# A change to a kernel

A Trainium2 kernel in raw Bass. Each change is traced through the code before it is run; then its result is given, and at the end why.

## The inputs

From the reference program:

~~~python
D_MODEL = 1024
BATCH = 1
SEQ = 256
DEPTH = 2
HEAD_DIM = 64
BLOCK = 128
A_HEADS = 8
A_KV_HEADS = 2
WINDOW = 128
B_HEADS = 8
FOX_BIAS_INIT = 3.0
C_HEADS = 8
IDX_HEADS = 4
IDX_DIM = 64
DSA_TOPK_MAX = 256
D_HEADS = 8
MLA_Q_RANK = 256
MLA_KV_RANK = 128
MLA_NOPE = 64
MLA_ROPE = 32
MLA_V = 64
ROPE_THETA = 10000.0
N_EXPERTS = 16
N_GROUPS = 4
EXPERTS_PER_GROUP = N_EXPERTS // N_GROUPS
TOPK_GROUPS = 1
TOPK_EXPERTS = 2
D_FF_EXPERT = 512
LN_EPS = 1e-5
RMS_EPS = 1e-6
ALPHA = (2 * DEPTH) ** 0.25
BETA = (8 * DEPTH) ** -0.25
N_EVEN = (DEPTH + 1) // 2
N_ODD = DEPTH // 2
MIX_WIDTH = A_HEADS * HEAD_DIM + B_HEADS * HEAD_DIM
EVEN_SIZES = (A_HEADS * HEAD_DIM, A_KV_HEADS * HEAD_DIM, A_KV_HEADS * HEAD_DIM,
              B_HEADS * HEAD_DIM, B_HEADS * HEAD_DIM, B_HEADS * HEAD_DIM, B_HEADS)
EVEN_VALUE_SLOTS = (2, 5)
ODD_VALUE_SLOTS = (2,)
N_SUB = 3
HALF_STEP = 0.5
D_FF = 2816
CONV_WIDTH = 4
EPS = 1e-6
LRU_WIDTH = D_MODEL
LRU_HEADS = 8
LRU_C = 8.0
def setup_inputs(seed=0):
    out = dict(first_inputs(seed))
    for name, value in second_inputs(seed + 1).items():
        if name != "x":
            out[name + "_2"] = value
    return out
def setup_inputs(seed=0):
    import zlib
    import numpy as np
    out = dict(_drawn_inputs(seed))
    spreads = {}
    factors = {'even_b_f': 40.008,
     'even_sinks': 2.713,
     'odd_q_norm': 8.0,
     'odd_kv_norm': 8.0,
     'lru_ba_2': 8.0,
     'lru_bx_2': 8.0,
     'ssd_conv_b_2': 3.327,
     'ssd_d_2': 3.231,
     'mlstm_conv_b_2': 2.97,
     'mlstm_norm_g_2': 2.886,
     'mlstm_skip_2': 4.309}
    for name, (base, spread) in spreads.items():
        noise = np.random.default_rng([zlib.crc32(name.encode()), seed]).standard_normal(out[name].shape)
        drawn = base * np.exp(spread * noise) if base else spread * noise
        out[name] = jnp.asarray(drawn.astype(out[name].dtype))
    for name, factor in factors.items():
        out[name] = (out[name] * factor).astype(out[name].dtype)
    return out
~~~

## The kernel

This version passes the check below. Parts that the changes do not touch are left out, as marked.

~~~python
from contextlib import ExitStack
import numpy as np
import concourse.bass as bass
from concourse import mybir
ALU = mybir.AluOpType
ACT = mybir.ActivationFunctionType
F32 = mybir.dt.float32
F32R = mybir.dt.float32r
AX = mybir.AxisListType
P = 128
T = 256
TT = T // P
D = 1024
KD = D // P
HD = 64
# ... lines 16 to 20 left out
CH = FG // P
NE, DFE = 16, 512
DFF = 2816
MOE_G = 2 * NE
FFN_G = DFF // FG
# ... lines 26 to 37 stand in the diff
    return [m for m, x in enumerate(MOD_POINTS) if x == (i, at)]
# ... lines 39 to 58 left out
C_ID, C_NEGW, C_NEGC, C_CAUS, C_TRIT, C_BD, C_COS, C_SIN, C_TIE, NCONST = np.cumsum(
# ... lines 60 to 64 left out
        self.name, self.kind, self.n, self.u, self.cb, self.ub, self.v2, self.me = name, kind, n, u, cb, ub, v2, me
        self.layer = self.i = self.sub = self.items = self.hs = self.sb = 0
        self.end, self.ln, self.scaled_by_pool = n, 0, False
        self.wb = self.we = self.pb = self.forget_used = 0
        self.pieces, self.used, self.n_proj, self.before = [], [], 0, None
class Head:
    def __init__(self, kind, h, scale, at, q, k, v):
        self.kind, self.h, self.scale, self.at, self.q, self.k, self.v = kind, h, scale, at, q, k, v
GROUPS = {"even": [("window", 0), ("window", 2), ("window", 4), ("window", 6),
# ... lines 74 to 81 left out
    for kind, first in GROUPS[name]:
# ... lines 83 to 135 left out
    items, plan = [], []
    def project(r, w, spans=None):
        src = w.rearrange("(k p) n -> p k n", p=P)
        for lo, hi in spans or [(lo, min(lo + PW, w.shape[1])) for lo in range(0, w.shape[1], PW)]:
# ... lines 140 to 142 left out
        r.n_proj = len(r.pieces)
# ... lines 144 to 191 left out
        r.ln = norms
        if r.kind in ("even", "moe", "odd"):
# ... lines 194 to 196 left out
    for r, after in zip(work, work[1:]):
        after.before = r
    for r, after in zip(plan, plan[1:]):
        r.scaled_by_pool = r.kind in ("even", "moe", "odd") and after.kind in ("even", "moe", "odd")
    return items, plan, v2
def program(nc, a, out):
    items, plan, v2_end = make_plan(a)
    with ExitStack() as ctx:
        sems = {}
        def S(name):
            if name not in sems:
                sems[name] = ctx.enter_context(nc.semaphore(name))
            return sems[name]
# ... lines 210 to 212 left out
        X = sb("X", [P, TT, D])
        XN = sb("XN", [P, TT, D])
        XT = sb("XT", [P, KD, T])
        ROWB = sb("ROWB", [P, 2, D])
        CON = sb("CON", [P, NCONST])
        COL = sb("COL", [P, ROW_TILES * P])
        MOD = sb("MOD", [P, 2, 72])
# ... lines 220 to 222 left out
        RW = sb("RW", [P, KD, NE])
        WF = sb("WF", [P, KD, 8])
        RB = sb("RB", [P, NE])
        SINK = sb("SINK", [P, 8])
        SSDD = sb("SSDD", [P, 8])
        MARKS = sb("MARKS", [1, 128])
        BF = sb("BF", [16, 8])
        WQKV = sb("WQKV", [P, 3, 16, 4])
        WGT = sb("WGT", [P, 4, 2, 8, 4])
        ST = sb("ST", [P, 192])
        NAR = 16192
        WGH, WGL = (sb(n, [P, 2, 2 * KD * P], F32R) for n in ("WGH", "WGL"))
        XTB = sb("XTB", [P, 2, KD, T], F32R)
        XTH, XTL = XTB[:, 0, :, :], XTB[:, 1, :, :]
        with nc.sbuf_tensor("AR", [P, NAR], F32) as AR:
            pass
        WDH, WDL = (sb(n, [P, 2, D], F32R) for n in ("WDH", "WDL"))
        W3H, W3L = (sb(n, [P, PIECE], F32R) for n in ("W3H", "W3L"))
        HTH, HTL = (sb(n, [P, 2, 512], F32R) for n in ("HTH", "HTL"))
# ... lines 242 to 246 left out
        PS = ctx.enter_context(nc.psum_tensor("PS", [P, 8, 512], F32))
        PSY = PS[:, 0:4, :].rearrange("p (t h) n -> p t (h n)", t=TT)
# ... lines 249 to 264 left out
            def c(self, ins):
                self.n += 1
                ins.then_inc(S(self.name), 1)
                self.e.wait_ge(S(self.name), self.n)
# ... lines 269 to 279 left out
        SPW = carve(A1 + 2 * T, 6, T)
# ... lines 281 to 300 left out
        XNF = XN[:, :, :].rearrange("p t d -> p (t d)")
# ... lines 302 to 330 left out
        GA = carve(0, 8, T)
# ... lines 332 to 346 left out
        ACD = carve(11784 + 4096, 64)
        H2_RS = carve(11784 + 2048, 2, T)
        G4 = XNF[:, 0:1536].rearrange("p (k c e) -> p k c e", c=4, e=8)
        K4 = XNF[:, 1536:1792].rearrange("p (k i c) -> p k i c", i=4, c=4)
# ... lines 351 to 361 left out
        SPX = [XN[0:4, 1, i * T:(i + 1) * T] for i in range(4)] + [EM[0:4, 0:T], PM[0:4, 0:T]]
# ... lines 363 to 384 left out
        BLK = [(0, P), (P, MW)]
# ... lines 386 to 392 stand in the diff
                roots += [(r.name, 0), (r.name, 1)]
# ... lines 394 to 401 stand in the diff
        HYB_TILES = [k for lo, hi in HYB_SPANS for k in range(lo // P, -(-hi // P))]
        TILE_OF = {r.name: [(p, j) for p in range(r.n_proj) for j in range(-(-r.pieces[p][3] // P))]
# ... lines 404 to 411 left out
        for n, it in enumerate(items):
# ... lines 413 to 415 left out
            LANDS.append(in_slot[n % SLOTS])
# ... lines 417 to 422 stand in the diff
            if k == KD:
# ... lines 424 to 426 left out
            hi, lo = (W[:, b, 0:k * w].rearrange("p (k w) -> p k w", k=k) for W in (WGH, WGL))
# ... lines 428 to 465 left out
        def _(sp):
# ... lines 467 to 520 left out
            for r in plan:
# ... lines 522 to 525 left out
                else:
# ... lines 527 to 536 stand in the diff
                pool.dma_start(dst, src, allow_slow_non_contiguous=True).then_inc(S(name), 16)
# ... lines 538 to 540 left out
            ld(BF[0:16, 2:3], a["ssd_a_log_2"].rearrange("a h -> h a"), "small_load")
# ... lines 542 to 561 stand in the diff
                src = a[name].rearrange(f"{' '.join(names)} -> ({' '.join(names)})").rearrange("(r c) -> r c", c=P)
                done = 0
                while done < n:
                    t, q = divmod(at + done, P)
                    m = min(n - done, P - q)
# ... lines 567 to 573 stand in the diff
            gmul(K4, K4, bc(WQKV[:, 0, :, :].unsqueeze(2), (P, 16, 4, 4)), ALU.mult).then_inc(S("fold"), 1)
            pool.wait_ge(S("fold"), 2)
            gmul(G4[:, :, 0:2, :], G4[:, :, 0:2, :], G4[:, :, 2:4, :], ALU.add).then_inc(S("fold"), 1)
# ... lines 577 to 587 left out
            for n, r in enumerate(plan):
# ... lines 589 to 641 left out
# ... lines 642 to 648 stand in the diff
# ... lines 649 to 664 left out
        def _(pe):
            mm = nc.tensor.matmul
            def columns():
                pe.wait_ge(S("con_load"), 16)
                pe.wait_ge(S("rows_load"), 16 * N_ROWS[0])
                for t in range(ROW_TILES):
                    m = min(P, NROWS - t * P)
                    nc.tensor.transpose(PS[:, 4 + t, 0:m], ROWS_IN[0:m, t * P:(t + 1) * P], ID[0:m, 0:m])\
                      .then_inc(S("cols_ps"), 1)
# ... lines 674 to 687 left out
            def out_piece(r, p, k0, split):
# ... lines 689 to 710 stand in the diff
                    pe.wait_ge(S("piece_lo"), r.pb + p + 1)
                    _, hi, lo = piece(r, p)
# ... lines 713 to 800 left out
            def forget_gates(r):
# ... lines 802 to 805 left out
                ins.then_inc(S("w_used"), 1)
            def even(r):
# ... lines 808 to 815 stand in the diff
# ... lines 816 to 863 left out
            def hidden_layer(r, beside):
                turn = MOD_TURNS.get(r.name)
                def gate_up(j):
# ... lines 867 to 870 left out
                    for m in range(2):
                        for k in range(KD):
# ... lines 873 to 875 left out
                            for q, (w_, x_) in enumerate(((WGH, XTH), (WGH, XTL), (WGL, XTH))):
# ... lines 877 to 907 stand in the diff
                    pe.wait_ge(S("mod_out"), turn)
# ... lines 909 to 914 stand in the diff
# ... lines 915 to 917 left out
            def moe(r):
                base, units, picks = N_PIECE * r.me, N_UNIT * r.me, (NE - DENSE) * r.me
                turn = MOD_TURNS[r.name]
# ... lines 921 to 1086 left out
                def slot_read(i):
                    if i == 2:
# ... lines 1089 to 1095 stand in the diff
                                 start=k == 0, stop=k == KD - 1)
# ... lines 1097 to 1139 left out
                scattered(NE - 2)
# ... lines 1141 to 1146 stand in the diff
            def mod(r):
# ... lines 1148 to 1330 left out
        BN = ST[:, 0:24].rearrange("p (t h s) -> p t h s", t=TT, h=2)
        MV = ST[:, 24:28].rearrange("p (t s) -> p t s", t=TT)
        EPSC, SD, RSTD, SSQ = ST[:, 28:30], ST[:, 30:32], ST[:, 32:34], ST[:, 34:36]
# ... lines 1334 to 1346 left out
        ENM = ST[:, 152:160].rearrange("p (t h) -> p t h", t=TT)
# ... lines 1348 to 1353 stand in the diff
            L = Lane(act, "act")
            c = L.c
            count = {"var": 0, "xres": 0, "sp": 0, "tile": 0, "ssq": 0}
            f = nc.scalar.activation
            def root_of_variance(eps):
# ... lines 1359 to 1364 stand in the diff
                    count["xres"] += 1
# ... lines 1366 to 1373 stand in the diff
                f(e, a_, ACT.Exp, scale=-1.0).then_inc(S("sp_e"), 1)
            def trn_out(r, u, mod=False, norm=False):
                for k in range(KD):
                    act.wait_ge(S("xt_ps"), 4 * u + k // 2 + 1)
                    src = PS[:, 4 + k // 2, (k % 2) * T:(k % 2 + 1) * T]
                    if mod:
                        i = r.layer * 3 + r.sub
                        f(XT[:, k, :], src, ACT.Identity, scale=MODA[:, i, k:k + 1],
                          bias=MOD[:, r.layer, r.sub * 24 + k:r.sub * 24 + k + 1]).then_inc(S("xt"), 1)
                    elif norm and r is not plan[0]:
                        n = {"moe0": 0, "odd": 1, "moe1": 2}[r.name] * KD + k
                        f(XT[:, k, :], src, ACT.Identity, scale=col("ln_g", n), bias=col("ln_b", n))\
                            .then_inc(S("xt"), 1)
                    else:
# ... lines 1388 to 1395 stand in the diff
                n = r.pieces[p][0]
                act.wait_ge(S(f"w_land{n % SLOTS}"), LANDS[n])
                if p >= 2:
                    act.wait_ge(S("w_used"), r.used[p - 2])
# ... lines 1400 to 1406 stand in the diff
                if r.kind == "moe":
                    expert_high(r, 0)
                    expert_high(r, 1)
                elif r.items:
                    split_high(r, 0, True)
                else:
                    high(r, 0)
                    high(r, 1)
# ... lines 1415 to 1468 left out
                              accum_out=SM[:, b, t:t + 1]).then_inc(S("p"), 1)
# ... lines 1470 to 1477 stand in the diff
                      PS[:, 4 * (i % 2):4 * (i % 2) + 4, :].rearrange("p (t h) n -> p t (h n)", t=TT)[:, :, 0:PW],
                      ACT.Copy).then_inc(S("tm_even"), 1)
# ... lines 1480 to 1490 stand in the diff
                    for p in range(3 * i, 3 * i + 3):
                        high(r, p + 2)
                    act.wait_ge(S("w_used"), r.used[3 * i + 2])
# ... lines 1494 to 1515 left out
                f(DKV.rearrange("p t h d -> p t (h d)"),
                  PS[:, 0:4, :].rearrange("p (t h) n -> p t (h n)", t=TT), ACT.Copy).then_inc(S("dqkv"), 1)
                attention(r, units_of("odd"))
                trn_out(r, r.u + 1)
# ... lines 1520 to 1526 stand in the diff
                q = TURN * MOD_TURNS[r.name] + m
                turn, k = q // TURN, q % TURN
                if q >= 2:
                    act.wait_ge(S("mod_acc"), q - 1)
                src = a["ada_w_2"][turn // 9, k * P:(k + 1) * P, AW * (turn % 9):AW * (turn % 9 + 1)]
                act.dma_start(ADW[:, q % 2, :], src).then_inc(S(f"mod_land{q % 2}"), 16)
# ... lines 1533 to 1545 left out
            def split_high(r, j, gate_up):
# ... lines 1547 to 1559 left out
                else:
# ... lines 1561 to 1563 left out
                    f(WDH[:, b, :], dn, ACT.Copy).then_inc(S("hi_dn"), 1)
            def hidden_start(r):
                split_high(r, 1, True)
# ... lines 1567 to 1578 stand in the diff
# ... lines 1579 to 1583 left out
                    if exists(r, j, 1):
# ... lines 1585 to 1592 stand in the diff
                    expert_high(r, PIECE_AT[i, what, h] + 4)
# ... lines 1594 to 1645 left out
# ... lines 1646 to 1652 stand in the diff
# ... lines 1653 to 1696 left out
                for i in range(PACK, NE):
# ... lines 1698 to 1705 left out
# ... lines 1706 to 1720 stand in the diff
                pass
            def tap(r, f_, raw, banks, dst, w, b, n, i):
                act.wait_ge(S("w_used"), r.wb + f_ + 1)
# ... lines 1724 to 1809 left out
            def mlstm(r):
# ... lines 1811 to 1851 left out
                for p in range(r.n_proj, len(r.pieces)):
                    high(r, p + 2)
# ... lines 1854 to 1860 stand in the diff
                final()
        @block.vector
        def _(dve):
# ... lines 1864 to 1866 left out
            count, marks = {"sp": 0}, [0]
            def mark():
                marks[0] += 1
                return V.memset(MARKS[0:1, marks[0]:marks[0] + 1], 0.0)
            def ts(out_, in_, s1, s2=None, o1=ALU.mult, o2=None):
                return V.tensor_scalar(out_, in_, s1, s2, o1, o2) if o2 is not None else \
                    V.tensor_scalar(out_, in_, s1, s2, o1)
            def tt(out_, x_, y_, op=ALU.mult):
                return V.tensor_tensor(out_, x_, y_, op)
            def stt(out_, x_, s, y_, o1, o2):
                return V.scalar_tensor_tensor(out=out_, in0=x_, scalar=s, in1=y_, op0=o1, op1=o2)
            def inverse(rstd, sd, name, what):
                dve.wait_ge(S("sd"), ROOT_AT[name, what])
                c(V.reciprocal(rstd, sd))
# ... lines 1881 to 1900 left out
            def low(r, p):
                if p >= len(r.pieces):
                    return
                dve.wait_ge(S("piece_hi"), r.pb + p + 1)
                raw, hi, lo = piece(r, p)
                tt(lo, raw, hi.bitcast(F32), ALU.subtract).then_inc(S("piece_lo"), 1)
            def first_low(r, m):
                if r.kind == "moe":
                    expert_low(r, m)
                elif r.items:
                    split_low(r, m, True)
                else:
                    low(r, m)
            def expert_low(r, p):
# ... lines 1915 to 1917 left out
                raw, hi, lo = expert_piece(r, p)
                tt(lo, raw, hi.bitcast(F32), ALU.subtract).then_inc(S("m_lo"), 1)
            def split_tiles(n, k0, src):
                V.tensor_copy(XTH[:, k0:k0 + 2, :], src).then_inc(S("x_high"), 1)
                dve.wait_ge(S("x_high"), n + 1)
                tt(XTL[:, k0:k0 + 2, :], src, XTH[:, k0:k0 + 2, :].bitcast(F32), ALU.subtract).then_inc(S("x_low"), 1)
# ... lines 1924 to 1961 stand in the diff
                mark().then_inc(S("diag"), 1)
            def residual_gate(r):
                dve.wait_ge(S("row"), r.v2 + 1)
                for t in range(TT):
                    if t == 0:
                        dve.wait_ge(S("y0"), work.index(r) + 1)
                    else:
# ... lines 1969 to 1974 stand in the diff
# ... lines 1975 to 2019 left out
            def columns():
                for t in range(ROW_TILES):
                    m = min(P, NROWS - t * P)
                    dve.wait_ge(S("cols_ps"), t + 1)
                    V.tensor_copy(COL[:, t * P:t * P + m], PS[:, 4 + t, 0:m]).then_inc(S("cols"), 1)
                dve.wait_ge(S("cols"), ROW_TILES)
                mark().then_inc(S("cols_done"), 1)
            def even(r):
                dve.wait_ge(S("x_load"), 32)
                for t in range(TT):
                    mark().then_inc(S(f"xn{t}"), 1)
# ... lines 2031 to 2061 stand in the diff
                residual_norm(r)
            def rope(dst1, dst2, x1, x2, cos, sin, s4):
                for s_, (x_, y_) in zip(s4, ((x1, cos), (x2, sin), (x1, sin), (x2, cos))):
                    c(tt(s_, x_, y_))
# ... lines 2066 to 2073 stand in the diff
                V.memset(QK[96:P, :, :], 0.0)
# ... lines 2075 to 2129 left out
            def route(r):
                v = [RT[:, k, :].rearrange("p (t e) -> p t e", t=TT) for k in range(12)]
                aff, sel, one1, one2, tmp, w = v[0], v[1], v[2], v[3], v[4], v[5]
# ... lines 2133 to 2139 stand in the diff
                    c(tt(RP[:, :, :, k], q[:, :, :, i], q[:, :, :, j], ALU.add))
# ... lines 2141 to 2152 left out
                c(V.tensor_reduce(m, w, AX.X, ALU.add))
# ... lines 2154 to 2160 stand in the diff
                c(tt(CMP, bc(KEY.unsqueeze(1), (P, 15, 15)), bc(KEY.unsqueeze(2), (P, 15, 15)), ALU.is_gt))
# ... lines 2162 to 2194 left out
            def mod_out(turn, src):
                w = AW // P
                dve.wait_ge(S("mod_ps"), turn + 1)
                tt(MOD[:, turn // 9, w * (turn % 9):w * (turn % 9 + 1)], src, col("ada_b_2", w * turn, w), ALU.add)\
                    .then_inc(S("mod_out"), 1)
            def hidden_layer(r):
                turn = MOD_TURNS.get(r.name)
                def hidden(j):
# ... lines 2203 to 2209 left out
                    if j >= 2:
                        dve.wait_ge(S("w_used"), r.wb + j - 1)
# ... lines 2212 to 2223 stand in the diff
                    if exists(r, j, 1):
# ... lines 2225 to 2233 left out
            def moe(r):
                base, units, picks = N_PIECE * r.me, N_UNIT * r.me, (NE - DENSE) * r.me
                turn = MOD_TURNS[r.name]
                def after(i, what, h):
                    expert_low(r, PIECE_AT[i, what, h] + 4)
# ... lines 2239 to 2291 left out
                    ins.then_inc(S("m_s"), 1)
# ... lines 2293 to 2300 stand in the diff
                    expert_low(r, p)
# ... lines 2302 to 2388 left out
            def modulation(r):
                subs = MOD_SUBS[r.name]
                dve.wait_ge(S("mod_out"), 3 * (subs[-1] + 1))
                for i in subs:
                    l, s = divmod(i, 3)
                    c(stt(MODA[:, i, :], MOD[:, l, 24 * s + 8:24 * s + 16], 1.0, col("norm_g_2", 8 * i, 8),
                          ALU.add, ALU.mult))
                    c(ts(MODG[:, i, :], MOD[:, l, 24 * s + 16:24 * s + 24], 1.0, 1.0 if s == 1 else 0.5,
                         ALU.add, ALU.mult))
# ... lines 2398 to 2513 left out
            def mlstm(r):
# ... lines 2515 to 2597 left out
                for q in range(1, 4):
# ... lines 2599 to 2612 stand in the diff
            dve.wait_ge(S("con_load"), 16)
# ... lines 2614 to 2617 left out
            if FINAL:
                final()
# ... lines 2620 to 2626 stand in the diff
# ... lines 2627 to 2635 left out
~~~

## The check

Each version is built for the chip and then run in the instruction-level simulator with its race detector on. The run must end, and the outputs must be finite and agree with the reference within bounds. A version can fail by a data race, a semaphore race, a deadlock, NaN or inf, wrong values, a read of memory that it has not written, or a refusal by the build. The simulator fills memory that was never written with NaN and refuses most reads of bytes that still belong to an earlier tile.

## Change 1, to the kernel above

~~~diff
--- before.py
+++ after.py
@@ -26,12 +26,13 @@
 TURN = 8
 AW = D
 MOD_TURNS = {"moe0": 0, "moe1": 3, "ffn00": 6, "ffn01": 10, "ffn10": 14}
-MOD_SUBS = {"moe1": (0, 1), "ffn00": (2,), "ffn01": (3,), "ffn10": (4, 5)}
+MOD_SUBS = {"moe1": (0,), "ffn00": (1, 2), "ffn01": (3,), "ffn10": (4,), "mlstm": (5,)}
+LAST_TURN = {"moe0": 2, "moe1": 5, "ffn00": 9, "ffn01": 13, "ffn10": 17}
 DENSE = 4
 PACK = 8
 PIECE = 2048
 N_PIECE = 6 * NE
-MOD_SLOTS = (2, 5, 8)
+MOD_SLOTS = (2, 5)
 MOD_POINTS = [(1, at) for at in range(6)] + [(2, 0), (2, 1)] + [(3, at) for at in range(6)] + [(4, 4)] * 2 + \
     [(5, 4)] * 2 + [(i, at) for i in (6, 7) for at in (1, 4, 4)]
 def mod_at(i, at):
@@ -386,7 +387,7 @@
         roots = []
         for r in plan:
             if r.kind in ("ffn", "hyb", "mlstm"):
-                roots.append((r.name, "begin"))
+                roots += [(r.name, f"begin{t}") for t in range(TT)]
             if r.name == "odd":
                 roots.append((r.name, "q"))
             if r.name == "hyb":
@@ -394,8 +395,8 @@
             if r.name == "mlstm":
                 roots += [(r.name, h) for h in range(4)]
             if r.kind in ("even", "odd", "moe"):
-                roots.append((r.name, "ln"))
-        roots.append(("final", "begin"))
+                roots += [(r.name, f"ln{t}") for t in range(TT)]
+        roots += [("final", f"begin{t}") for t in range(TT)]
         ROOT_AT = {x: n + 1 for n, x in enumerate(roots)}
         work = [r for r in plan if r.kind != "mod"]
         AFTER = {r.name: after for r, after in zip(work, work[1:])}
@@ -417,6 +418,8 @@
             GU_LANDS.append(gu_slot[n % SLOTS])
         def exists(r, j, ahead):
             return j + ahead < CH * r.items
+        def early(r):
+            return bool(r.before and r.before.items) and (r.items > 0 or len(r.pieces) % 2 == 0)
         def piece(r, p):
             n, width, c, w, k = r.pieces[p]
             b = (p + len(r.pieces)) % 2
@@ -527,10 +530,11 @@
                     for n in range(r.n, r.end):
                         freed(n - SLOTS)
                         load(n % SLOTS, items[n])
-            sp.wait_ge(S("final"), 1)
-            sp.dma_start(out[0].rearrange("(t p) d -> p t d", p=P), XN[:, :, :]).then_inc(S("stored"), 16)
-            sp.wait_ge(S("stored"), 16)
-        N_SMALL, N_ROWS, N_FOLD = 30, [0], 10
+            for t in range(TT):
+                sp.wait_ge(S("final"), t + 1)
+                sp.dma_start(out[0][t * P:(t + 1) * P, :], XN[:, t, :]).then_inc(S("stored"), 16)
+            sp.wait_ge(S("stored"), 16 * TT)
+        N_SMALL, N_LATER, N_ROWS, N_FOLD = 7, 23, [0], 10
         @block.gpsimd
         def _(pool):
             def ld(dst, src, name):
@@ -542,20 +546,6 @@
             ld(BF[0:4, 3:4], a["mlstm_b_gates_2"][:, 0:4].rearrange("a h -> h a"), "small_load")
             ld(BF[0:4, 4:5], a["mlstm_b_gates_2"][:, 4:8].rearrange("a h -> h a"), "small_load")
             ld(SINK[:, :], a["even_sinks"][0].partition_broadcast(P), "small_load")
-            ld(RB[:, :], a["router_b"].partition_broadcast(P), "small_load")
-            ld(RW[:, :, :], a["router_w"].rearrange("(k p) e -> p k e", p=P), "small_load")
-            for half in range(2):
-                ld(SSDD[64 * half:64 * half + 64, :],
-                   a["ssd_d_2"][0].rearrange("(t h) -> h t", h=2)[half].partition_broadcast(64), "small_load")
-            for i, w in enumerate(("mlstm_wq_2", "mlstm_wk_2", "mlstm_wv_2")):
-                ld(WQKV[:, i, :, :], a[w][0].rearrange("(t n) i o -> (n i) t o", t=16), "small_load")
-            for i in range(4):
-                for w in range(3):
-                    ld(G4[i::4, 16 * w:16 * w + 16, :, :].rearrange("n k c e -> n k (c e)"),
-                       a["mlstm_w_gates_2"][0][2048 * w:2048 * (w + 1), :].rearrange("(t n c) e -> n t (c e)", n=32, c=4),
-                       "small_load")
-                ld(K4[i::4, :, :, :].rearrange("n k i c -> n k (i c)"),
-                   a["mlstm_wk_2"][0].rearrange("(t n) i o -> n t (i o)", n=32), "small_load")
             for name, (at, n) in ROWS.items():
                 shape = a[name].shape
                 names = "abcde"[:len(shape)]
@@ -567,7 +557,22 @@
                     ld(ROWS_IN[q:q + m, t * P:(t + 1) * P], src[done:done + m, :], "rows_load")
                     N_ROWS[0] += 1
                     done += m
-            pool.wait_ge(S("small_load"), 16 * N_SMALL)
+            pool.wait_ge(S("piece_hi"), 3)
+            ld(RB[:, :], a["router_b"].partition_broadcast(P), "later_load")
+            ld(RW[:, :, :], a["router_w"].rearrange("(k p) e -> p k e", p=P), "later_load")
+            for half in range(2):
+                ld(SSDD[64 * half:64 * half + 64, :],
+                   a["ssd_d_2"][0].rearrange("(t h) -> h t", h=2)[half].partition_broadcast(64), "later_load")
+            for i, w in enumerate(("mlstm_wq_2", "mlstm_wk_2", "mlstm_wv_2")):
+                ld(WQKV[:, i, :, :], a[w][0].rearrange("(t n) i o -> (n i) t o", t=16), "later_load")
+            for i in range(4):
+                for w in range(3):
+                    ld(G4[i::4, 16 * w:16 * w + 16, :, :].rearrange("n k c e -> n k (c e)"),
+                       a["mlstm_w_gates_2"][0][2048 * w:2048 * (w + 1), :].rearrange("(t n c) e -> n t (c e)", n=32, c=4),
+                       "later_load")
+                ld(K4[i::4, :, :, :].rearrange("n k i c -> n k (i c)"),
+                   a["mlstm_wk_2"][0].rearrange("(t n) i o -> n t (i o)", n=32), "later_load")
+            pool.wait_ge(S("later_load"), 16 * N_LATER)
             gmul = nc.gpsimd.tensor_tensor
             by_row = WQKV[:, :, :, :].rearrange("p w t c -> p (w t) c")
             gmul(G4, G4, bc(by_row.unsqueeze(3), (P, 48, 4, 8)), ALU.mult).then_inc(S("fold"), 1)
@@ -642,7 +647,7 @@
                 if r.name == "mlstm":
                     pool.wait_ge(S("w_used"), r.wb)
                     pool.wait_ge(S("xt_ps"), 4 * (r.u + 1))
-                    pool.wait_ge(S("small_load"), 16 * N_SMALL)
+                    pool.wait_ge(S("later_load"), 16 * N_LATER)
                     for h in range(4):
                         if h == 2:
                             pool.wait_ge(S("row_ps"), r.v2 + 1)
@@ -689,22 +694,25 @@
                 pe.wait_ge(S("piece_lo"), r.pb + p + 1)
                 pe.wait_ge(S("x_low"), split + k0 // 2 + 1)
                 _, hi, lo = piece(r, p)
-                for k in range(2):
-                    for t in range(TT):
-                        for q, (x_, w_) in enumerate(((XTH, hi), (XTH, lo), (XTL, hi))):
-                            for h in range(2):
-                                if p == len(r.pieces) - 1 and k == 1 and t == 1 and q == 0 and h == 0:
-                                    ins.then_inc(S("y0"), 1)
-                                ins = mm(PSY[:, t, 512 * h:512 * h + 512], x_[:, k0 + k, t * P:(t + 1) * P],
-                                         w_[:, k, 512 * h:512 * h + 512], start=p == r.n_proj and k == 0 and q == 0,
-                                         stop=p == len(r.pieces) - 1 and k == 1 and q == 2, skip_group_check=True)
+                last = p == len(r.pieces) - 1
+                by_k = [(k, t) for k in range(2) for t in range(TT)]
+                for k, t in sorted(by_k, key=lambda x: x[1]) if last else by_k:
+                    if last and k == 0 and t == 1:
+                        ins.then_inc(S("y0"), 1)
+                    for q, (x_, w_) in enumerate(((XTH, hi), (XTH, lo), (XTL, hi))):
+                        for h in range(2):
+                            ins = mm(PSY[:, t, 512 * h:512 * h + 512], x_[:, k0 + k, t * P:(t + 1) * P],
+                                     w_[:, k, 512 * h:512 * h + 512], start=p == r.n_proj and k == 0 and q == 0,
+                                     stop=last and k == 1 and q == 2, skip_group_check=True)
                 ins.then_inc(S("w_used"), 1)
             def project(r, evac):
                 for p in range(r.n_proj):
                     w, i, c0 = r.pieces[p][3], p // 3, PC * (p % 3)
-                    if p == 6:
+                    if r.kind == "even" and p == 6:
                         forget_gates(r)
-                    if p == 8:
+                    if r.kind == "even" and p == 8:
+                        pe.wait_ge(S("tm_even"), 2)
+                        columns()
                         pe.wait_ge(S("forget"), 1)
                     if c0 == 0 and i >= 2:
                         pe.wait_ge(S(evac), i - 1)
@@ -808,8 +816,6 @@
                 trn(r.u, X)
                 pe.wait_ge(S("xt"), 8 * (r.u + 1))
                 project(r, "tm_even")
-                pe.wait_ge(S("tm_even"), 2)
-                columns()
                 pe.wait_ge(S("ct"), 1)
                 pe.wait_ge(S("cols"), ROW_TILES)
                 for t in range(TT):
@@ -877,31 +883,45 @@
                                 ins = mm(PS[:, 4 + b, m * T:(m + 1) * T], w_[:, b, w], x_[:, k, :],
                                          start=k == 0 and q == 0, stop=k == KD - 1 and q == 2)
                     ins.then_inc(S("gate_up"), 1)
-                def down(j):
+                def ready(j):
                     pe.wait_ge(S("lo_dn"), r.cb + j + 1)
                     pe.wait_ge(S("hidden"), r.cb + j + 1)
-                    first = j == 0
+                def rows(j, t, terms):
                     last = not exists(r, j, 1)
                     b = j % 2
-                    for t in range(TT):
-                        for q, (h_, w_) in enumerate(((HTH, WDH), (HTH, WDL), (HTL, WDH))):
-                            for h in range(2):
-                                if last and t == 1 and q == 0 and h == 0:
-                                    ins.then_inc(S("y0"), 1)
-                                ins = mm(PSY[:, t, 512 * h:512 * h + 512], h_[:, b, t * P:(t + 1) * P],
-                                         w_[:, b, 512 * h:512 * h + 512], start=first and q == 0,
-                                         stop=last and q == 2, skip_group_check=True)
-                    ins.then_inc(S("w_used"), 1)
+                    for q in terms:
+                        h_, w_ = ((HTH, WDH), (HTH, WDL), (HTL, WDH))[q]
+                        for h in range(2):
+                            ins = mm(PSY[:, t, 512 * h:512 * h + 512], h_[:, b, t * P:(t + 1) * P],
+                                     w_[:, b, 512 * h:512 * h + 512], start=j == 0 and q == 0,
+                                     stop=last and q == 2, skip_group_check=True)
+                    return ins
+                def down(j):
+                    ready(j)
+                    rows(j, 0, (0, 1, 2))
+                    rows(j, 1, (0, 1, 2)).then_inc(S("w_used"), 1)
+                def last_downs(j):
+                    ready(j)
+                    rows(j, 0, (0, 1, 2))
+                    rows(j, 1, (0,))
+                    ready(j + 1)
+                    rows(j + 1, 0, (0, 1, 2)).then_inc(S("y0"), 1)
+                    rows(j, 1, (1, 2)).then_inc(S("w_used"), 1)
+                    rows(j + 1, 1, (0, 1, 2)).then_inc(S("w_used"), 1)
                 gate_up(0)
                 beside()
                 for j in range(CH * r.items):
                     if exists(r, j, 1):
                         gate_up(j + 1)
-                    if turn is not None and j % 5 == 4 and j < 20:
+                    if turn is not None and j % 5 == 4 and j < 15:
                         if j == 4:
                             pe.wait_ge(S("row"), r.v2 + 1)
                         mod_sums(turn + j // 5, PS[:, 6, 0:AW // P])
-                    down(j)
+                    if exists(r, j, 2):
+                        down(j)
+                    elif exists(r, j, 1):
+                        last_downs(j)
+                last_sums(r)
             def mod_sums(turn, dst):
                 pe.wait_ge(S("mod_acc"), TURN * (turn + 1))
                 if turn:
@@ -909,6 +929,9 @@
                 for m in range(AW // P):
                     ins = mm(dst[:, m:m + 1], ADC[:, m * P:(m + 1) * P], ONES[:, 0:1], start=True, stop=True)
                 ins.then_inc(S("mod_ps"), 1)
+            def last_sums(r):
+                if r.name in LAST_TURN:
+                    mod_sums(LAST_TURN[r.name], PS[:, 6, 0:AW // P])
             def gate_row(r):
                 pe.wait_ge(S("diag"), r.v2 + 1)
                 for j in range(2):
@@ -1089,7 +1112,7 @@
                         pe.wait_ge(S("m_route"), 5 * r.me + 5)
                 trn(r.u, X)
                 pe.wait_ge(S("xt"), 8 * (r.u + 1))
-                pe.wait_ge(S("small_load"), 16 * N_SMALL)
+                pe.wait_ge(S("later_load"), 16 * N_LATER)
                 for t in range(TT):
                     for k in range(KD):
                         ins = mm(PS[:, 0, NE * t:NE * t + NE], XT[:, k, t * P:(t + 1) * P], RW[:, k, :],
@@ -1141,6 +1164,7 @@
                 down_picked(NE - 1, 0)
                 down_picked(NE - 1, 1)
                 scattered(NE - 1)
+                last_sums(r)
             def ffn(r):
                 trn(r.u, XN)
                 hidden_layer(r, lambda: gate_row(r))
@@ -1348,6 +1372,7 @@
         GTOK = ST[:, 160:176].rearrange("p (m t h) -> p m t h", m=2, t=TT)
         DEN = ST[:, 176:178]
         M8 = ST[:, 178:186]
+        NMR0 = ST[:, 186:187]
         M8B = ST[:, 104:112]
         @block.scalar
         def _(act):
@@ -1359,6 +1384,14 @@
                 count["var"] += 1
                 act.wait_ge(S("var"), count["var"])
                 f(SD, MV[:, :, 1], ACT.Sqrt, bias=eps).then_inc(S("sd"), 1)
+            def norm_roots(r):
+                for t in range(TT):
+                    count["var"] += 1
+                    act.wait_ge(S("var"), count["var"])
+                    f(SD[:, t:t + 1], MV[:, t, 1:2], ACT.Sqrt, bias=EPSC[:, 0:1]).then_inc(S("sd"), 1)
+                    if t == 0 and r.scaled_by_pool:
+                        act.wait_ge(S("norm_in"), r.ln + 1)
+                        f(X[:, 0, :], X[:, 0, :], ACT.Identity, scale=RSTD[:, 0:1], bias=NMR0).then_inc(S("xn0"), 1)
             def root_of_squares():
                 f(ST[0:1, 94:95], EPSC[0:1, 1:2], ACT.Sqrt)
                 for t in range(TT):
@@ -1366,8 +1399,8 @@
                     act.wait_ge(S("xres"), count["xres"])
                     f(XN[:, t, :], X[:, t, :], ACT.Square, scale=D ** -0.5, accum_out=SSQ[:, t:t + 1])\
                         .then_inc(S("ssq"), 1)
-                act.wait_ge(S("ssq"), count["xres"])
-                f(SD, SSQ, ACT.Sqrt, bias=EPSC[:, 1:2]).then_inc(S("sd"), 1)
+                    act.wait_ge(S("ssq"), count["xres"])
+                    f(SD[:, t:t + 1], SSQ[:, t:t + 1], ACT.Sqrt, bias=EPSC[:, 1:2]).then_inc(S("sd"), 1)
             def softplus_exp(e, a_):
                 count["sp"] += 1
                 act.wait_ge(S("sp_a"), count["sp"])
@@ -1388,8 +1421,6 @@
                         f(XT[:, k, :], src, ACT.Copy).then_inc(S("xt"), 1)
             def squares(r):
                 root_of_squares()
-                act.wait_ge(S("rstd"), r.v2 + 1)
-                f(XN[:, 1, :], X[:, 1, :], ACT.Copy, scale=RSTD[:, 1:2]).then_inc(S("xn1"), 1)
             def high(r, p):
                 if p >= len(r.pieces):
                     return
@@ -1400,7 +1431,7 @@
                 elif r.before and r.before.kind == "moe":
                     act.wait_ge(S("m_used"), N_PIECE * (r.before.me + 1) - 2)
                 elif r.cb:
-                    act.wait_ge(S("gate_up"), r.cb)
+                    act.wait_ge(S("gate_up"), r.cb - 1 + (p + len(r.pieces)) % 2)
                 raw, hi, _ = piece(r, p)
                 f(hi, raw, ACT.Copy).then_inc(S("piece_hi"), 1)
             def prepare(r):
@@ -1470,8 +1501,9 @@
             def even(r):
                 trn_out(r, r.u)
                 prepare(r)
+                act.dma_start(CON[:, P:NCONST], a["const"][:, P:NCONST]).then_inc(S("con_load"), 16)
                 for i in range(3):
-                    for p in range(3 * i, 3 * i + 3):
+                    for p in range(3 * i, 3 * i + 3 if i < 2 else 8):
                         high(r, p + 2)
                     act.wait_ge(S("w_used"), r.used[3 * i + 2])
                     f(TM[:, :, PW * i:PW * (i + 1)],
@@ -1480,11 +1512,12 @@
                     if i == 1:
                         softplus_exp(SPW[0:8, 2, :], SPW[0:8, 1, :])
                 attention(r, units_of("even"))
+                high(r, r.n_proj + 1)
                 trn_out(r, r.u + 1)
                 for p in range(r.n_proj, len(r.pieces)):
                     high(r, p + 2)
                 prepare(AFTER[r.name])
-                root_of_variance(EPSC[:, 0:1])
+                norm_roots(r)
             def odd(r):
                 trn_out(r, r.u, norm=True)
                 for i, w in enumerate((PW, ODD_IN - PW)):
@@ -1520,7 +1553,7 @@
                 for p in range(r.n_proj, len(r.pieces)):
                     high(r, p + 2)
                 prepare(AFTER[r.name])
-                root_of_variance(EPSC[:, 0:1])
+                norm_roots(r)
             def mod_load(r, m):
                 if m >= TURN * (3 if r.kind == "moe" else 4):
                     return
@@ -1567,12 +1600,15 @@
                 if r.wb:
                     act.wait_ge(S("w_used"), r.wb)
                 split_high(r, 0, False)
-                if r.name in MOD_TURNS:
-                    mod_load(r, 0)
-                    mod_load(r, 1)
             def hidden_layer(r):
                 modulated = r.name in MOD_TURNS
+                after = AFTER[r.name] if r.name in AFTER else None
                 for j in range(CH * r.items):
+                    if after and early(after) and not exists(r, j, 1):
+                        if after.items:
+                            split_high(after, 0, True)
+                        else:
+                            high(after, 0)
                     act.wait_ge(S("gate_up"), r.cb + j + 1)
                     if j >= 2:
                         act.wait_ge(S("hidden"), r.cb + j - 1)
@@ -1585,8 +1621,10 @@
                         split_high(r, j + 1, False)
                     if modulated and (j + 1) % 5 < 4:
                         mod_load(r, TURN * ((j + 1) // 5) + 2 * ((j + 1) % 5))
-                if r.name in AFTER:
-                    prepare(AFTER[r.name])
+                if after and not after.items:
+                    if not early(after):
+                        high(after, 0)
+                    high(after, 1)
             def moe(r):
                 base, units, picks = N_PIECE * r.me, N_UNIT * r.me, (NE - DENSE) * r.me
                 def after(i, what, h):
@@ -1646,7 +1684,7 @@
                 expert_high(r, 3)
                 act.wait_ge(S("m_route_ps"), 3 * r.me + 1)
                 f(RT[:, 0, :], PS[:, 0, 0:TT * NE], ACT.Sigmoid).then_inc(S("m_prep"), 1)
-                act.wait_ge(S("con_load"), 16 + 32 * (r.me + 1))
+                act.wait_ge(S("con_load"), 32 + 32 * (r.me + 1))
                 f(TRI[:, :], TRI_IN, ACT.Copy).then_inc(S("m_prep"), 1)
                 act.wait_ge(S("x_low"), r.sb + KD // 2)
                 after(0, "up", 0)
@@ -1706,15 +1744,18 @@
                     after(i - 1, "down", 0)
                     sums_high(i - 1)
                     packed_silu(i)
+                    after(i - 1, "down", 1)
                     packed_high(i)
-                    after(i - 1, "down", 1)
                 sums_high(NE - 1)
                 prepare(AFTER[r.name])
-                root_of_variance(EPSC[:, 0:1])
+                norm_roots(r)
             def ffn(r):
+                if r.name in MOD_TURNS:
+                    mod_load(r, 0)
+                    mod_load(r, 1)
                 squares(r)
+                trn_out(r, r.u, True)
                 hidden_start(r)
-                trn_out(r, r.u, True)
                 gate_row_out(r)
                 hidden_layer(r)
             def mod(r):
@@ -1854,7 +1895,7 @@
                 prepare(AFTER[r.name])
             def final():
                 root_of_squares()
-            act.dma_start(CON[:, :], a["const"][:, 0:NCONST]).then_inc(S("con_load"), 16)
+            act.dma_start(CON[:, 0:P], a["const"][:, 0:P]).then_inc(S("con_load"), 16)
             for r in plan:
                 {"even": even, "odd": odd, "moe": moe, "mod": mod, "ffn": ffn, "hyb": hyb, "mlstm": mlstm}[r.kind](r)
             if FINAL:
@@ -1924,38 +1965,44 @@
             def residual_norm(r):
                 if r.ln:
                     dve.wait_ge(S("x_ready"), r.ln)
+                def finish(t):
+                    inverse(RSTD[:, t:t + 1], SD[:, t:t + 1], r.name, f"ln{t}")
+                    if not r.scaled_by_pool:
+                        stt(X[:, t, :], X[:, t, :], RSTD[:, t:t + 1], ROWB[:, 1, :], ALU.mult, ALU.add)\
+                            .then_inc(S("xres"), 1)
+                    elif t == 0:
+                        stt(NMR0, MV[:, 0, 0:1], -1.0, RSTD[:, 0:1], ALU.mult, ALU.mult).then_inc(S("norm_in"), 1)
+                    else:
+                        ts(X[:, t, :], X[:, t, :], MV[:, t, 0:1], RSTD[:, t:t + 1], ALU.subtract, ALU.mult)\
+                            .then_inc(S("xn1"), 1)
                 for t in range(TT):
                     if t == 0:
                         dve.wait_ge(S("y0"), work.index(r) + 1)
                     else:
                         dve.wait_ge(S("w_used"), r.we)
                     c(stt(X[:, t, :], X[:, t, :], ALPHA, PSY[:, t, :], ALU.mult, ALU.add))
+                    if t and r.name in LAST_TURN:
+                        mod_out(LAST_TURN[r.name], PS[:, 6, 0:AW // P])
+                    if t:
+                        finish(0)
                     V.bn_stats(BN[:, t, 0, :], X[:, t, 0:512])
                     c(V.bn_stats(BN[:, t, 1, :], X[:, t, 512:1024]))
-                    ins = V.bn_aggr(MV[:, t, :], BN[:, t, :, :])
-                    if t == 0:
-                        c(ins)
-                ins.then_inc(S("var"), 1)
-                inverse(RSTD, SD, r.name, "ln")
-                for t in range(TT):
-                    ts(X[:, t, :], X[:, t, :], MV[:, t, 0:1], RSTD[:, t:t + 1], ALU.subtract, ALU.mult)\
-                        .then_inc(S(f"normed{t}"), 1)
-                for t in range(TT):
-                    dve.wait_ge(S(f"normed{t}"), r.ln + 1)
+                    c(V.bn_aggr(MV[:, t, :], BN[:, t, :, :]))
+                    mark().then_inc(S("var"), 1)
+                    if not r.scaled_by_pool:
+                        dve.wait_ge(S("ln_load"), 32 * (r.ln + 1))
+                        c(stt(X[:, t, :], X[:, t, :], MV[:, t, 0:1], ROWB[:, 0, :], ALU.subtract, ALU.mult))
+                finish(1)
                 if r.scaled_by_pool:
                     return
-                dve.wait_ge(S("ln_load"), 32 * (r.ln + 1))
-                for t in range(TT):
-                    c(tt(X[:, t, :], X[:, t, :], ROWB[:, 0, :]))
-                    tt(X[:, t, :], X[:, t, :], ROWB[:, 1, :], ALU.add).then_inc(S("xres"), 1)
                 dve.wait_ge(S("xres"), TT)
                 mark().then_inc(S("x_ready"), 1)
             def begin(r):
-                dve.wait_ge(S("sd"), ROOT_AT[r.name, "begin"])
-                V.reciprocal(RSTD, SD).then_inc(S("rstd"), 1)
-                dve.wait_ge(S("rstd"), r.v2 + 1)
-                ts(XN[:, 0, :], X[:, 0, :], RSTD[:, 0:1]).then_inc(S("xn0"), 1)
-                first_low(r, 0)
+                for t in range(TT):
+                    inverse(RSTD[:, t:t + 1], SD[:, t:t + 1], r.name, f"begin{t}")
+                    ts(XN[:, t, :], X[:, t, :], RSTD[:, t:t + 1]).then_inc(S(f"xn{t}"), 1)
+                if not early(r):
+                    first_low(r, 0)
             def diagonals(r):
                 i = r.layer * 3 + r.sub
                 c(tt(DG, bc(ID.unsqueeze(1), (P, KD, P)), bc(MODG[:, i, :].unsqueeze(2), (P, KD, P))))
@@ -1969,6 +2016,8 @@
                         dve.wait_ge(S("w_used"), r.we)
                     c(tt(XN[:, t, :], PSY[:, t, :], ROWB[:, 0, :]))
                     tt(X[:, t, :], X[:, t, :], XN[:, t, :], ALU.add).then_inc(S("xres"), 1)
+                if r.name in LAST_TURN:
+                    mod_out(LAST_TURN[r.name], PS[:, 6, 0:AW // P])
                 dve.wait_ge(S("xres"), TT * (r.v2 + 2))
             def attention(r, units, beside=None):
                 n = len(units)
@@ -2031,31 +2080,38 @@
                 first_low(r, 0)
                 split_x(r)
                 first_low(r, 1)
-                for p in range(6):
-                    low(r, p + 2)
+                low(r, 2)
                 V.memset(QF[HD:P, :, :], 0.0)
+                low(r, 3)
                 V.memset(KF[HD:P, :, :], 0.0)
                 c(V.memset(KZ, 0.0))
+                low(r, 4)
                 V.tensor_copy(QF[HD:HD + 8, :, :], bc(ID[HD:HD + 8, HD:HD + 8].unsqueeze(2), (8, 8, T)))
-                dve.wait_ge(S("w_used"), r.forget_used)
                 dve.wait_ge(S("small_load"), 16 * N_SMALL)
                 c(ts(NSINK, SINK[:, :], -1.0))
+                for p in range(5, 8):
+                    low(r, p)
+                dve.wait_ge(S("w_used"), r.forget_used)
                 ts(SPW[0:8, 0, :], PS[0:8, 3, 0:T], -1.0, BF[0:8, 0:1], ALU.mult, ALU.subtract).then_inc(S("forget"), 1)
                 dve.wait_ge(S("forget"), 1)
-                softplus(SPW[0:8, 5, :], *[SPW[0:8, k, :] for k in range(5)])
+                def last_low(k):
+                    if k == 1:
+                        low(r, 8)
+                softplus(SPW[0:8, 5, :], *[SPW[0:8, k, :] for k in range(5)], beside=last_low)
                 c(V.tensor_tensor_scan(NCT[0:8, :], ONES[0:8, :], SPW[0:8, 5, :], 0.0, ALU.mult, ALU.add))
                 ts(CT[0:8, :], NCT[0:8, :], -1.0).then_inc(S("ct"), 1)
                 V.tensor_copy(KF[HD:HD + 8, :, :], bc(NCT[0:8, :].unsqueeze(1), (8, 4, T)))
-                for p in range(6, r.n_proj):
-                    low(r, p + 2)
                 columns()
+                low(r, 9)
                 dve.wait_ge(S("ct_ps"), 1)
                 V.tensor_copy(CTOK.rearrange("p t h -> p (t h)"), PS[:, 4, 0:16]).then_inc(S("ctok"), 1)
                 dve.wait_ge(S("ctok"), 1)
+                dve.wait_ge(S("con_load"), 32)
                 dve.wait_ge(S("fold"), N_FOLD)
                 attention(r, units_of("even"))
                 for t in range(TT):
                     mark().then_inc(S(f"xn{t}"), 1)
+                low(r, r.n_proj + 1)
                 split_x(r, True)
                 for p in range(r.n_proj, len(r.pieces)):
                     low(r, p + 2)
@@ -2066,8 +2122,6 @@
                 c(tt(dst1, s4[0], s4[1], ALU.subtract))
                 c(tt(dst2, s4[2], s4[3], ALU.add))
             def odd(r):
-                for t in range(TT):
-                    mark().then_inc(S(f"xn{t}"), 1)
                 first_low(r, 0)
                 split_x(r)
                 first_low(r, 1)
@@ -2133,7 +2187,7 @@
                 grp, gone, gtmp = v[6][:, :, 0:4], v[7][:, :, 0:4], v[8][:, :, 0:4]
                 m = RT[:, 9, 0:2]
                 dve.wait_ge(S("m_prep"), 2 * r.me + 1)
-                dve.wait_ge(S("small_load"), 16 * N_SMALL)
+                dve.wait_ge(S("later_load"), 16 * N_LATER)
                 c(tt(sel, aff, bc(RB[:, :].unsqueeze(1), (P, TT, NE)), ALU.add))
                 q = sel.rearrange("p t (g e) -> p t g e", g=4)
                 for k, (i, j) in enumerate(((0, 1), (0, 2), (0, 3), (1, 2), (1, 3), (2, 3))):
@@ -2154,7 +2208,7 @@
                 c(V.reciprocal(m, m))
                 c(tt(v[11], w, bc(m.unsqueeze(2), (P, TT, NE))))
             def rank(r):
-                dve.wait_ge(S("con_load"), 16 + 32 * (r.me + 1))
+                dve.wait_ge(S("con_load"), 32 + 32 * (r.me + 1))
                 dve.wait_ge(S("m_route_ps"), 3 * r.me + 2)
                 c(stt(KEY, PS[:, 1, 1:NE], 16.0, EID, ALU.mult, ALU.subtract))
                 mark().then_inc(S("m_route"), 1)
@@ -2212,12 +2266,15 @@
                     then(tt(HR[:, b, :], SG[:, b, :], PS[:, 4 + b, T:2 * T]))
                     then(V.tensor_copy(HTH[:, b, 0:T], HR[:, b, :]))
                     tt(HTL[:, b, 0:T], HR[:, b, :], HTH[:, b, 0:T].bitcast(F32), ALU.subtract).then_inc(S("hidden"), 1)
+                after = AFTER[r.name] if r.name in AFTER else None
                 for j in range(CH * r.items):
+                    if after and early(after) and not exists(r, j, 1):
+                        first_low(after, 0)
                     q = TURN * (turn + j // 5) + 2 * (j % 5) if turn is not None and j % 5 < 4 and j < 20 else None
                     hidden(j)
                     if exists(r, j, 2):
                         split_low(r, j + 2, True)
-                    if turn is not None and j % 5 == 0 and 5 <= j <= 20:
+                    if turn is not None and j % 5 == 0 and 5 <= j <= 15:
                         mod_out(turn + j // 5 - 1, PS[:, 6, 0:AW // P])
                     if q is not None:
                         mod_product(q)
@@ -2293,8 +2350,6 @@
                 def products(i, at):
                     for m in mod_at(i, at):
                         mod_product(TURN * turn + m)
-                for t in range(TT):
-                    mark().then_inc(S(f"xn{t}"), 1)
                 first_low(r, 0)
                 split_x(r)
                 for p in range(1, 4):
@@ -2599,14 +2654,14 @@
                     out_split(q)
                 low(r, r.n_proj + 6)
                 low(r, r.n_proj + 7)
+                modulation(r)
                 residual_gate(r)
             def final():
-                inverse(RSTD, SD, "final", "begin")
                 dve.wait_ge(S("late_load"), 80)
                 for t in range(TT):
-                    c(ts(XN[:, t, :], X[:, t, :], RSTD[:, t:t + 1]))
-                    c(tt(XN[:, t, :], XN[:, t, :], ROWB[:, 1, :]))
-                mark().then_inc(S("final"), 1)
+                    inverse(RSTD[:, t:t + 1], SD[:, t:t + 1], "final", f"begin{t}")
+                    stt(XN[:, t, :], X[:, t, :], RSTD[:, t:t + 1], ROWB[:, 1, :], ALU.mult, ALU.mult)\
+                        .then_inc(S("final"), 1)
             c(V.memset(ONES[:, :], 1.0))
             V.memset(EPSC[:, 0:1], LN_EPS)
             c(V.memset(EPSC[:, 1:2], EPS))
@@ -2620,7 +2675,7 @@
             else:
                 for t in range(TT):
                     c(V.tensor_copy(XN[:, t, :], X[:, t, :]))
-                mark().then_inc(S("final"), 1)
+                    mark().then_inc(S("final"), 1)
 def kernel(**inputs):
     import concourse.bacc as bacc
     from concourse.bass_utils import run_bass_kernel_spmd
~~~

### Trace

1. Hunks in order.
   - Plan: `MOD_SUBS` regrouped, `LAST_TURN` added, `MOD_SLOTS` cut to two.
   - Roots per token tile (`ln0`, `ln1`, `begin0`, `begin1`), and `early(r)`.
   - SP stores each half of XN after `final` 1 and 2.
   - Pool: 23 loads move to `later_load`, after `piece_hi` 3.
   - PE: `out_piece` by tile, `columns` inside `project`, `last_downs`, `last_sums` into bank 6.
   - ACT: `NMR0` at ST column 186, `norm_roots`, reordered `high` and `mod_load`, split CON load, early first weights.
   - DVE: `finish`, two-tile `begin`, late `mod_out`, moved `low` calls, `modulation` in `mlstm`, new `final`.

2. Load counts. The moved loads are RB 1, RW 1, SSDD 2, WQKV 3, G4 12 and K4 4, total 23. The remainder is 30 - 23 = 7, as declared. Readers RW on PE and RB on DVE now wait for 368 on `later_load`. Pool folds only after that same wait, and DVE passes `fold` 10 before attention, so later DVE reads of SSDD are behind it. `piece_hi` 3 needs ACT's third split and PE's use of the first piece; neither needs Pool's fold. No cycle appears.

3. CON. Does a reader of columns beyond P run too early? Identity occupies the first block, and the early PE transposes, `QF` and `columns` use only ID. The second DMA is issued after `trn_out`, which needs PE transposes made with ID, so the first load has landed. DVE waits 32 before attention; moe waits 32 + 32 * (r.me + 1). The issue point of the moe additions to `con_load` is left out, so an overlap there is not shown.

4. Even projection. Groups 0, 1, 2 use banks 0-3, 4-7, 0-3. At p = 8 PE waits `tm_even` 2, so banks 4-7 have been read, and `columns` writes there. Forget gates sit in bank 3, which DVE reads before `forget`. ACT splits 5, 6, 7 for i = 1, evacuates, serves the exponential, then splits 8 and 9. DVE lows 5-7 come before forget, low 8 inside `softplus`, low 9 after `columns`, low 10 after attention. ACT makes high 10 after attention too. The sequence covers 0..10 once, and the tail begins at 11. The body of `softplus` is left out; its call at k == 1 has to follow `sp_a`, and nothing printed contradicts that.

5. `out_piece` last trip: order (0,0), (1,0), (0,1), (1,1). At (0,1), `ins` is the last matmul of tile 0, so `y0` marks banks 0-1 complete. PE then writes banks 2-3 while DVE reads 0-1. The Trainium skill's PSUM page separates different banks, so this closes.

6. `residual_norm`, scaled case. At t = 0 DVE finishes statistics with `c` and marks `var`. ACT writes SD column 0. At t = 1 DVE adds into X tile 1, then `finish(0)` waits `ln0`, makes RSTD and NMR0 and raises `norm_in`. ACT waits r.ln + 1 and scales X tile 0: rstd*x - mean*rstd, the former value. Its increment replaces the deleted `xn0` mark; DVE's tile 1 write carries `xn1`. DVE does not touch X tile 0 meanwhile, and its next `residual_norm` waits `x_ready`. NMR0 at 186 lies after M8's 178:186 and inside 192. The removed `normed` waits guarded only DVE's own order in printed lines; Pool's wait is left out, and its overwrite of X would have to follow the transposes that need xn0 and xn1.

7. Unscaled case: (x - mean)*g is serialised by `c`, then times rstd plus b raises `xres`. Both ROWB rows are behind `ln_load`. The algebra agrees. ACT consumes `xres` per tile.

8. Squares and `begin`. ACT's square of tile 0 completes at `ssq` before its root; DVE writes XN tile 0 after that root. Tile 1 is alike. `first_low` stands outside the tile loop, so it runs once. Removing `rstd` leaves no printed waiter.

9. Hidden layer, 22 chunks if FG is 256. For j = 20 PE has issued `gate_up(21)` and enters `last_downs(20)`. Tile 0 of chunk 20, one term of tile 1, then `ready(21)`, tile 0 of chunk 21, `y0`, then the rest. Could `ready(21)` wait for ever on DVE's new early `first_low`? ACT makes the matching high half before its last gate, needing gate_up cb - 1, already issued before PE's stall. `hidden(21)` needs `w_used` only to chunk 19. The raw weights of chunk 21 are all split by the end of the previous trip, so the slots can be released. The wait closes on printed counts; the rule in `freed` is left out.

10. Buffers for early pieces. An even piece count gives piece 0 buffer 0, with wait cb - 1: chunk 20 has finished with buffer 0. Piece 1 gives buffer 1 and wait cb. An odd count gives piece 0 buffer 1 and wait cb. Each is correct. For `ffn00`, `early` must be false after moe, since only `prepare` serves it there. The default `items` is 0, and the assignment for moe is left out, so this stays open without evidence of a fault.

11. Modulation turns. ffn00: PE sums turns 6, 7, 8 at j = 4, 9, 14, and DVE takes them at 5, 10, 15. Turn 9's products are at j = 15..18, and it is summed by `last_sums`, taken in `residual_gate`. ffn00's subs need 9 turns, available; ffn01 needs 12 of 10..13, available; ffn10 needs 15; mlstm needs 18, left by ffn10's last turn. moe1 needs only 3. MOE points number 24, so turns 2 and 5 have all their products before `last_sums`.

12. Bank 6 after `last_sums`. Could the next transposes overwrite it before DVE reads? In moe0, `mod_out` precedes `finish(0)`, hence `norm_in`, ACT and xn0. In ffn, `mod_out` precedes `begin`, which raises xn0. Gate chunks use banks 4 and 5. The use of bank 6 by the final moe experts precedes the last scatter that consumes their results.

13. ACT order. `mod_load` q = 48 waits mod_acc 47, and q = 80 waits 79, so the same ADW slot is free of its own reader. Whether ADW shares arena bytes with hyb is left out. This moves a DMA ahead of the former w_used wait, so it is the largest unseen risk. In moe, the swap puts `after(i - 1, "down", 1)` ahead of `packed_high(i)`; the printed PE tail shows down(i) after its own hidden, and no cycle is visible.

14. Final: each XN half is written by DVE once its own square and root are complete, then stored. 32 on `stored` closes both DMAs.

15. Forecast: no certain fault follows from the printed lines. The riskiest new access is ACT's in-place scale of X tile 0 beside DVE's work on tile 1, closed by `act.wait_ge(S("norm_in"), r.ln + 1)`. Residual doubt lies with ADW's placement, moe's `items` and the hidden `softplus`. The version should pass.

Verdict before the run: it passes the check (chance of passing: 70 in 100).

### Result

The version passed the check. It also gave the right result on a Trainium2 chip.

## Why change 1 passed

A near version failed with a data race:

~~~text
PsumBankConflict: PSUM bank conflict (core 0): DVE READ(PS) and the earlier PE WRITE(PS) both use PSUM bank 6, partitions 0-31, and nothing orders them: the earlier instruction is PE instruction #2429 and engine DVE is only synchronized with PE instructions through #2423.
Prior Instruction I-4417 :  PE Matmult out=[dt.float32@PS_set+3328:[[4096, 128], [1, 128]]] in=[dt.float32@CON_set:[[1872, 128], [1, 128]], dt.float32@X_set+640:[[2048, 128], [1, 128]]] start_tensor_calc=True stop_tensor_calc=True is_transpose=True tile_size=(128, 128) tile_position=(0, 0) 
[cut]
~~~

From that version to this one:

~~~diff
--- before.py
+++ after.py
@@ -1982,4 +1982,6 @@
                         dve.wait_ge(S("w_used"), r.we)
                     c(stt(X[:, t, :], X[:, t, :], ALPHA, PSY[:, t, :], ALU.mult, ALU.add))
+                    if t and r.name in LAST_TURN:
+                        mod_out(LAST_TURN[r.name], PS[:, 6, 0:AW // P])
                     if t:
                         finish(0)
@@ -1991,6 +1993,4 @@
                         dve.wait_ge(S("ln_load"), 32 * (r.ln + 1))
                         c(stt(X[:, t, :], X[:, t, :], MV[:, t, 0:1], ROWB[:, 0, :], ALU.subtract, ALU.mult))
-                if r.name in LAST_TURN:
-                    mod_out(LAST_TURN[r.name], PS[:, 6, 0:AW // P])
                 finish(1)
                 if r.scaled_by_pool:
~~~

The weak point is PSUM bank 6 after `last_sums(r)`. PE leaves the last turn's sums there, and the next layer's transposes reuse the bank. In a scaled `residual_norm`, `finish(0)` raises `norm_in`; ACT then scales X tile 0 and raises `xn0`, and that lets PE start `trn` on tile 0. This version calls `mod_out(LAST_TURN[r.name], PS[:, 6, 0:AW // P])` before `finish(0)`. DVE's read is therefore ahead of the whole chain.

The near version called it after the loop, with `finish(0)` already done. Its message fits: output offset 3328 is 6*512 + 256, the right half of bank 6, and input `X_set+640` is tile 0, k = 5. DVE was synchronised with PE only through #2423, and the transpose is #2429. The layer is likely moe0 followed by odd, the only scaled pair with a `LAST_TURN` entry; the message does not name it. The deciding rule, that a read and a write of one bank and quadrant on two engines need an order, is in the message and in the Trainium skill's PSUM page, which adds that the chip raises an error instead of stalling. In the ffn layers `mod_out` precedes `begin`, which raises `xn0`.

The trace in hindsight. The forecast was right. Step 12 decided it: "`mod_out` precedes `finish(0)`, hence `norm_in`, ACT and xn0". The near run breaks exactly that order. Step 6 walks the same loop and leaves the call out, and step 15 ranks ACT's in-place scale as the riskiest access instead of bank 6.

Step 13 is false in "the printed PE tail shows down(i) after its own hidden": the printed tail has `down_picked(NE - 1, 0)`, `down_picked(NE - 1, 1)`, `scattered(NE - 1)` and `last_sums(r)`, with no hidden wait.

Steps 3, 4, 6, 9, 10, 12 and 13 rested partly on left-out lines. The pass settles for this build the doubts about the `con_load` additions, `softplus`, Pool's wait, `freed`, moe's `items` and ADW's placement.

To carry over. When a normalisation is split per tile so that the first tile's finish releases the next layer's transposes, check that every pending read of a PSUM bank those transposes reuse stands before that first release, not merely before the last tile's finish.
